# A change to a kernel

A Trainium2 kernel in raw Bass. Each change is traced through the code before it is run; then its result is given, and at the end why.

## The inputs

From the reference program:

~~~python
D_MODEL = 1024
BATCH = 1
SEQ = 1024
DEPTH = 2
CHUNK = 64
N_MIXERS = 2
N_A_LAYERS = (DEPTH + 1) // 2
N_B_LAYERS = DEPTH // 2
RMS_EPS = 1e-6
A_HEAD_DIM = 128
A_HEADS = D_MODEL // A_HEAD_DIM
A_SUB = 16
A_NSUB = CHUNK // A_SUB
B_HEAD_DIM = 64
B_Q_HEADS = D_MODEL // B_HEAD_DIM
B_KV_HEADS = 2
B_GROUP = B_Q_HEADS // B_KV_HEADS
B_KV_WIDTH = B_KV_HEADS * B_HEAD_DIM
WINDOW = 128
WINDOW_CHUNKS = WINDOW // CHUNK
B_IN_WIDTH = D_MODEL + 2 * B_KV_WIDTH + D_MODEL
kernel_name = "hybrid_hgrn2_swa_sink_alibi_sandwich"
_drawn_inputs = setup_inputs
def setup_inputs(seed: int = 0) -> dict:
    key = jax.random.key(seed)
    ks = jax.random.split(key, 12)
    s = D_MODEL ** -0.5
    return {
        "x": jax.random.normal(ks[0], (BATCH, SEQ, D_MODEL), jnp.float32),
        "norm_pre": 1.0 + 0.02 * jax.random.normal(ks[1], (DEPTH, D_MODEL), jnp.float32),
        "norm_post": 1.0 + 0.02 * jax.random.normal(ks[2], (DEPTH, D_MODEL), jnp.float32),
        "a_w_in": s * jax.random.normal(ks[3], (N_A_LAYERS, D_MODEL, 4 * D_MODEL), jnp.float32),
        "a_lb_logits": 0.5 * jax.random.normal(ks[4], (N_A_LAYERS, D_MODEL), jnp.float32),
        "a_norm": 1.0 + 0.02 * jax.random.normal(ks[5], (N_A_LAYERS, D_MODEL), jnp.float32),
        "a_w_out": s * jax.random.normal(ks[6], (N_A_LAYERS, D_MODEL, D_MODEL), jnp.float32),
        "b_w_in": s * jax.random.normal(ks[7], (N_B_LAYERS, D_MODEL, B_IN_WIDTH), jnp.float32),
        "b_sinks": 0.5 * jax.random.normal(ks[8], (N_B_LAYERS, B_Q_HEADS), jnp.float32),
        "b_w_out": s * jax.random.normal(ks[9], (N_B_LAYERS, D_MODEL, D_MODEL), jnp.float32),
    }
def setup_inputs(seed=0):
    import zlib
    import numpy as np
    out = dict(_drawn_inputs(seed))
    spreads = {}
    factors = {'a_norm': 2.851, 'b_sinks': 3.059}
    for name, (base, spread) in spreads.items():
        noise = np.random.default_rng([zlib.crc32(name.encode()), seed]).standard_normal(out[name].shape)
        drawn = base * np.exp(spread * noise) if base else spread * noise
        out[name] = __import__('jax').numpy.asarray(drawn.astype(out[name].dtype))
    for name, factor in factors.items():
        out[name] = (out[name] * factor).astype(out[name].dtype)
    return out
~~~

## The kernel

This version passes the check below. Parts that the changes do not touch are left out, as marked.

~~~python
from collections import namedtuple
import numpy as np
import concourse.bass as bass
from concourse import mybir
F32 = mybir.dt.float32
F32R = mybir.dt.float32r
I32 = mybir.dt.int32
ALU = mybir.AluOpType
ACT = mybir.ActivationFunctionType
AX_X = mybir.AxisListType.X
P = 128
D = 1024
T = 1024
KB = D // P
# ... lines 15 to 23 left out
HEADS = D // P
A_BLOCKS = 4
# ... lines 26 to 28 left out
NJ = 4
# ... lines 30 to 33 left out
FIRST_B = FIRST_A + A_BLOCKS * HEADS
EARLY = (HEADS - 1, 2 * (NJ - 1))
BLK_B = A_BLOCKS * HEADS
BLK_END = BLK_B + B_KV_BLOCKS + 4 * NJ
def build(nc, x, norm_pre, norm_post, a_w_in, a_lb_logits, a_norm, a_w_out, b_w_in, b_sinks,
# ... lines 39 to 51 left out
    lb_col = sb("lb_col", [P, HEADS])
    lb_tmp = sb("lb_tmp", [P, HEADS])
    log1mlb_col = sb("log1mlb_col", [P, HEADS])
    gn_col = sb("gn_col", [P, HEADS])
# ... lines 56 to 67 left out
    split_hi = sb("split_hi", [P, 2, KB, P], F32R)
    split_lo = sb("split_lo", [P, 2, KB, P], F32R)
# ... lines 70 to 136 left out
    names = """
# ... lines 138 to 143 left out
        hi_ready lo_ready block_done last_half out_w_hi out_w_even_lo out_w_odd_lo
# ... lines 145 to 151 left out
        update_done state_step o_done o_squared square_hi_ready square_lo_ready mean_done mean_logged rstd_ready o_scaled mixed_ready
        early_hi_ready early_lo_ready mix_hi_ready mix_lo_ready out_tile_done y_squared y_logged y_rms y_scaled x1_ready
# ... lines 154 to 159 left out
    S = namedtuple("Semaphores", names)(*(nc.alloc_semaphore(n) for n in names))
# ... lines 161 to 166 left out
    def low_part(layer, m):
        return (S.out_w_odd_lo if m % 2 else S.out_w_even_lo), 4 * layer + m // 2 + 1
# ... lines 169 to 171 left out
    def first(value):
        return isinstance(value, int) and value == 0
    def row_tile(dram, t):
        return dram[0, ds(t * P, P), :].rearrange("p (k n) -> p k n", k=KB)
    def mixed_tile(t):
        return mixed[:, :, ds(t * P, P)]
# ... lines 178 to 188 left out
    with nc.Block() as block:
        @block.sync
        def _(sp):
# ... lines 192 to 204 left out
            def out_weights(layer, w, w_raw_place):
                for m in range(KB):
                    half, k = m // 4, m % 4 * 2
                    if m == 0:
                        sp.wait_ge(S.last_half, (HEADS, HEADS + NJ)[layer])
                    elif half and k == 0:
                        sp.wait_ge(S.block_done, (BLK_B, BLK_END)[layer])
# ... lines 212 to 219 left out
            load(0, a_cols[:, :, ds(A_COLUMN[0], P)], FIRST_A)
            load_x(2)
            load(1, a_cols[:, :, ds(A_COLUMN[1], P)], FIRST_A + 1)
            load_x(3)
            a_head(0, 2)
            with sp.Fori(1, HEADS) as h:
                a_head(h)
            out_weights(0, a_w_out, woA_raw)
            load(0, b_cols[:, :, D:D + P], FIRST_B)
            load(1, b_cols[:, :, D + P:D + 2 * P], FIRST_B + 1)
            with sp.Fori(1, NJ + 1) as i:
                for j in range(4):
                    column = i * 2 * P + ((GATE_COLUMN if j < 2 else 0) + (j % 2) * P - 2 * P)
                    load(j % 2, b_cols[:, :, ds(column, P)], i * 4 + (FIRST_B - 2 + j))
            out_weights(1, b_w_out, woB_raw)
            tokens = slice((TB - 1) * P, T)
            for half in range(2):
                k = slice(half * KB // 2, (half + 1) * KB // 2)
                sp.wait_ge(S.x1_ready, 2 * TB + half)
                sp.dma_start(row_tile(out, TB - 1)[:, k], mixed[:, k, tokens]).then_inc(S.last_stored, 16)
            sp.wait_ge(S.last_stored, 32)
        @block.gpsimd
        def _(pool):
            pool.dma_start(ident[:], identity).then_inc(S.ident_loaded, 16)
            pool.dma_start(masks[:], score_masks).then_inc(S.const_loaded, 16)
            with nc.allow_non_contiguous_dma("columns of 1024 numbers"):
                pool.dma_start(lb_tmp[:], a_lb_logits[0].rearrange("(h p) -> p h", p=P))\
                    .then_inc(S.const_loaded, 16)
                pool.dma_start(gn_col[:], a_norm[0].rearrange("(h p) -> p h", p=P))\
                    .then_inc(S.const_loaded, 16)
                for blk in range(2):
                    pool.dma_start(sink[blk * DH:(blk + 1) * DH],
                                   b_sinks[0].rearrange("(j b e) -> b j e", j=NJ, b=2)[blk]
                                   .partition_broadcast(DH)).then_inc(S.const_loaded, 16)
            for t in range(X_SLOTS, TB):
                pool.wait_ge(S.in_scaled, t - X_SLOTS + 1)
                pool.dma_start(x_in[:, t % X_SLOTS], x[0, t * P:(t + 1) * P, :]).then_inc(x_in_loaded[t], 16)
            pool.memset(ones[:].bitcast(F32), 1.0 / P).then_inc(S.ones_set, 1)
# ... lines 258 to 267 stand in the diff
            pool.dma_start(gain_pre[:], gain_row(norm_pre, 1)).then_inc(S.gains_loaded, 16)
            def load_resid(source, layer, t, slot):
                pool.wait_ge(S.mix_lo_ready, t + (TB * layer + 1))
                if not (isinstance(t, int) and t + layer < 2):
                    pool.wait_ge(resid_loaded[slot], (t - slot) * 8 + 64 * layer)
                pool.dma_start(mixed_tile(t), row_tile(source, t)).then_inc(resid_loaded[slot], 16)
            def store(target, layer, t, stored):
                pool.wait_ge(S.x1_ready, t + (TB * layer + 1))
                pool.dma_start(row_tile(target, t), mixed_tile(t)).then_inc(stored, 16)
            for slot in range(2):
                load_resid(x, 0, slot, slot)
            with pool.Fori(1, TB // 2) as i:
                for slot in range(2):
                    load_resid(x, 0, i * 2 + slot, slot)
                    store(x1_store, 0, i * 2 + (slot - 2), S.resid_stored)
            for t in range(TB - 2, TB):
                store(x1_store, 0, t, S.resid_stored)
            pool.wait_ge(S.out_tile_done, TB)
            pool.memset(q_even[:], 0.0).then_inc(S.zeroB_set, 1)
            pool.memset(q_odd[:], 0.0).then_inc(S.zeroB_set, 1)
            pool.memset(k_band[:, 0, :], 0.0).then_inc(S.zeroB_set, 1)
            pool.memset(v_swap[:, 0, :], 0.0).then_inc(S.zeroB_set, 1)
            pool.wait_ge(S.h_turned, TB)
            pool.dma_start(bias[:], alibi).then_inc(S.bias_loaded, 16)
            pool.dma_start(gain_last[:], gain_row(norm_post, 1)).then_inc(S.gain_last_loaded, 16)
            pool.wait_ge(S.k_raw_ready, 1)
            for g in range(KV):
                for half in range(2):
                    pool.dma_start(k_both[half * DH:(half + 1) * DH, g, :], k_raw[g * DH:(g + 1) * DH, :])\
                        .then_inc(S.k_both_loaded, 16)
            pool.wait_ge(S.k_both_loaded, 16 * 4)
            pool.wait_ge(S.v_tok_ready, 1)
            pool.wait_ge(S.zeroB_set, 4)
            pool.tensor_copy(v_swap[0:DH], v_tok[0:DH]).then_inc(S.v_swap_ready, 1)
            pool.wait_ge(S.v_swap_ready, 1)
            pool.tensor_copy(v_swap[DH:P, 1:TB, :], v_tok[DH:P, 0:TB - 1, :]).then_inc(S.v_swap_ready, 1)
            pool.wait_ge(S.v_swap_ready, 2)
            def bands(g):
# ... lines 306 to 315 left out
                cols = slice(g * DH, (g + 1) * DH)
# ... lines 317 to 331 left out
        def _(pe):
# ... lines 333 to 340 left out
            def project(slot, half, h_hi, h_lo, rows=range(KB)):
                toks = slice(half * HALF, (half + 1) * HALF)
                for k in rows:
                    last = three_pass(proj_ps[slot][:, half, :], split_hi[:, slot, k, :], split_lo[:, slot, k, :],
# ... lines 345 to 361 left out
            for j in range(2):
                project(j, 1, hA_hi, hA_lo).then_inc(S.block_done, 1)
# ... lines 364 to 381 left out
            def updates(p):
                pe.wait_ge(S.val_tok_ready, p + 1)
                pe.wait_ge(S.k_dec_tok_ready, p + 1)
                for r in range(NPAIR - 1):
                    cols = slice(r * P, (r + 1) * P)
# ... lines 387 to 409 left out
            def outputs(p):
# ... lines 411 to 413 left out
                for r in range(NPAIR):
                    cols = slice(r * P, (r + 1) * P)
# ... lines 416 to 420 left out
            def means(p):
                pe.wait_ge(S.square_lo_ready, p + 1)
                for half in range(2):
                    toks = slice(half * HALF, (half + 1) * HALF)
# ... lines 425 to 427 left out
            def head_projections(h, between, first_block=0):
                free = ((S.gate_ready, 0), (S.val_ready, 0), (S.log_nf_ready, 1), (S.silu_q_ready, 1))
                for j in range(first_block, A_BLOCKS):
                    pe.wait_ge(S.lo_ready, h * A_BLOCKS + (j + 1))
                    sem, plus = free[j]
                    if plus or not first(h):
                        pe.wait_ge(sem, h + plus)
                    if j == 2:
                        pe.wait_ge(S.f_abs, h + 1)
                    for half in range(2):
                        last = project(j % 2, half, hA_hi, hA_lo)
                        if half == 1:
                            last.then_inc(S.block_done, 1)
# ... lines 441 to 447 left out
            with pe.Fori(1, HEADS) as h:
                head_projections(h, steps)
            last_head = HEADS - 1
            def early(t, half, *rows):
                early_rows(0, t, half, range(*rows))
            def out_rows(layer, slot, half, rows):
                w_hi, w_lo = ((woA_hi, woA_lo), (woB_hi, woB_lo))[layer]
                cols = slice(half * HALF, (half + 1) * HALF)
                for k in rows:
                    last = three_pass(proj_ps[slot][:, half, :], split_hi[:, slot, k, :], split_lo[:, slot, k, :],
                                      w_hi[:, k, cols], w_lo[:, k, cols], k == 0, k == KB - 1)
                return last
            def early_rows(layer, t, half, rows):
                if rows[0] == 0 and half == 0:
                    pe.wait_ge(S.early_lo_ready, 2 * layer + t + 1)
                    banks = (((S.gate_ready, HEADS),), ((S.val_ready, HEADS),),
                             ((S.q_even_ready, 2 * NJ - 1), (S.q_odd_ready, 2 * NJ - 1)),
                             ((S.q_even_ready, 2 * NJ), (S.q_odd_ready, 2 * NJ)))[2 * layer + t]
                    for sem, value in banks:
                        pe.wait_ge(sem, value)
                for k in rows:
# ... lines 469 to 488 left out
            early(0, 0, 5, EARLY[0])
# ... lines 490 to 493 left out
            early(0, 1, 4, EARLY[0])
            early(1, 0, 0, 3)
            means(last_head)
            early(1, 0, 3, EARLY[0])
            early(1, 1, 0, 4)
            pe.wait_ge(S.mix_lo_ready, 1)
            for half in range(2):
                last = out_rows(0, 0, half, range(EARLY[0], KB))
            last.then_inc(S.out_tile_done, 1)
            pe.wait_ge(S.mix_lo_ready, 2)
            out_rows(0, 1, 0, range(EARLY[0], KB))
# ... lines 505 to 520 left out
            for slot in range(2):
                project(slot, 1, hB_hi, hB_lo).then_inc(S.block_done, 1)
# ... lines 523 to 560 left out
            def step_projections(i, between):
                for j in range(4):
# ... lines 563 to 569 left out
                    else:
                        pe.wait_ge(S.gate_ready, i * 2 + (HEADS + j - 1))
                    for quarter in range(4):
                        rows = range(quarter % 2 * (KB // 2), (quarter % 2 + 1) * (KB // 2))
                        last = project(j % 2, quarter // 2, hB_hi, hB_lo, rows)
                        if quarter == 3:
                            last.then_inc(S.block_done, 1)
# ... lines 577 to 587 left out
            early_rows(1, 0, 0, range(2, EARLY[1]))
# ... lines 589 to 591 left out
            early_rows(1, 0, 1, range(2, EARLY[1] - 1))
            values_of(p, 0)
            early_rows(1, 0, 1, range(EARLY[1] - 1, EARLY[1]))
            turn_probs(p, 1)
            logits_of(p, 3)
            early_rows(1, 1, 0, range(EARLY[1]))
            values_of(p, 1)
            pe.wait_ge(S.mix_lo_ready, TB + 1)
            for half in range(2):
                pe.wait_ge(*low_part(1, half * 4 + 3))
                last = out_rows(1, 0, half, range(EARLY[1], KB))
# ... lines 603 to 605 left out
            out_rows(1, 1, 0, range(EARLY[1], KB))
# ... lines 607 to 615 left out
        def _(act):
            def exp_and_log():
                nc.scalar.preload_act_table_set("natural_log_exp_and_others")
            def inverse_rms(source, junk, col, squared, logged, ready, n, loaded):
                act.wait_ge(S.cols_set, 2)
                for sem, value in loaded:
                    act.wait_ge(sem, value)
# ... lines 623 to 629 left out
            def split_block(n, slot, free):
                act.wait_ge(raw_loaded[slot], (n - slot) * 8 + 16)
                if free is not None:
                    act.wait_ge(*free)
                nc.scalar.copy(split_hi[:, slot], w_raw[:, slot]).then_inc(S.hi_ready, 1)
            def split_out_weights(layer, m, raw, w_hi):
                act.wait_ge(out_w_loaded[m], 16 * layer + 16)
                nc.scalar.copy(out_part(w_hi, m), out_part(raw, m)).then_inc(S.out_w_hi, 1)
# ... lines 638 to 643 left out
            def high_in(t):
                act.wait_ge(S.in_turned, t + 1)
                nc.scalar.copy(hA_hi[:, :, ds(t * P, P)], mix_flat[t % 2].rearrange("p (k n) -> p k n", k=KB))\
# ... lines 647 to 661 left out
            def value_buffer(p):
                act.wait_ge(S.block_done, p * A_BLOCKS + A_BLOCKS)
                nc.scalar.copy(val[:], flat(proj_ps[1])).then_inc(S.val_ready, 1)
            def values_by_token(p):
                act.wait_ge(S.val_turned, p + 1)
                nc.scalar.copy(val[:], mix_flat[0]).then_inc(S.val_tok_ready, 1)
            def keys_by_token(p):
                act.wait_ge(S.k_dec_turned, p + 1)
                nc.scalar.copy(k_dec[:], mix_flat[1]).then_inc(S.k_dec_tok_ready, 1)
            def forget_gate(h):
                act.wait_ge(S.block_done, h * A_BLOCKS + 1)
# ... lines 673 to 689 left out
            def silu_query(h):
                act.wait_ge(S.block_done, h * A_BLOCKS + 2)
                if not first(h):
                    act.wait_ge(S.q_dec_ready, h)
                nc.scalar.activation(silu_q[:], flat(proj_ps[1]), ACT.Silu).then_inc(S.silu_q_ready, 1)
            def silu_gate(h):
                act.wait_ge(S.block_done, h * A_BLOCKS + 3)
                nc.scalar.activation(mixed[:, ds(h, 1), :].rearrange("p a n -> p (a n)"), flat(proj_ps[0]),
                                     ACT.Silu).then_inc(S.gate_ready, 1)
            def decays_near(h):
                act.wait_ge(S.d3_ready, h + 1)
                act.wait_ge(S.k_gate_ready, h + 1)
                nc.scalar.activation(tmp2[:], tmp1[:], ACT.Exp).then_inc(S.e3q_ready, 1)
                nc.scalar.activation(tmp1[:], tmp1[:], ACT.Exp, scale=-1.0).then_inc(S.e3k_ready, 1)
                act.wait_ge(S.d21_ready, h + 1)
                nc.scalar.activation(tmp3[:], tmp3[:], ACT.Exp).then_inc(S.e21_ready, 1)
            def decays_far(h):
                act.wait_ge(S.b_ready, h + 1)
                if not first(h):
                    act.wait_ge(S.k_dec_ready, h)
                nc.scalar.activation(chunk_decay[:], halves(b_cum)[:, :, :, CHUNK - 1], ACT.Exp)\
                    .then_inc(S.decay_ready, 1)
                act.wait_ge(S.q3_ready, h + 1)
                nc.scalar.activation(tmp2[:], b_cum[:], ACT.Exp).then_inc(S.eb_ready, 1)
                act.wait_ge(S.dq1_ready, h + 1)
                nc.scalar.activation(tmp1[:, 0:HALF], tmp1[:, 0:HALF], ACT.Exp).then_inc(S.eq1_ready, 1)
                act.wait_ge(S.dkd_ready, h + 1)
                nc.scalar.activation(tmp3[:], tmp3[:], ACT.Exp).then_inc(S.ekd_ready, 1)
            def keep_level0(p):
                act.wait_ge(S.level1_kept, p + 1)
                act.wait_ge(S.level0_done, p + 1)
                nc.scalar.copy(scores[0:CHUNK, :, CHUNK:P],
                               mix_ps[0][0:CHUNK, 0, :].rearrange("p (r c) -> p r c", c=CHUNK))\
                    .then_inc(S.level0_kept, 1)
            def square_output(p):
                act.wait_ge(S.o_done, p + 1)
                nc.scalar.activation(rstd[:], mix_flat[1], ACT.Square).then_inc(S.o_squared, 1)
                act.wait_ge(S.o_squared, p + 1)
                nc.scalar.copy(square_hi[:], rstd[:]).then_inc(S.square_hi_ready, 1)
            def inverse_head_rms(p):
                act.wait_ge(S.mean_done, p + 1)
# ... lines 731 to 736 stand in the diff
                    split_block(n, j % 2, (S.block_done, n - 1) if not (first(h) and j < 2) else None)
                if previous:
                    next_block(1)
                    value_buffer(h - 1)
                    values_by_token(h - 1)
                    keys_by_token(h - 1)
                next_block(2)
                forget_gate(h)
                next_block(3)
                if previous:
                    keep_level0(h - 1)
                silu_query(h)
                exp_and_log()
                if previous:
                    square_output(h - 1)
                decays_near(h)
                if previous:
# ... lines 754 to 759 stand in the diff
            head(0, False, True)
            with act.Fori(1, HEADS - 1) as h:
                head(h, True, True)
            head(HEADS - 1, True, False)
            last = HEADS - 1
# ... lines 765 to 775 stand in the diff
                nc.scalar.copy(split_hi[:, t, rows], mixed_tile(t)[:, rows]).then_inc(S.mix_hi_ready, 1)
# ... lines 777 to 783 stand in the diff
            split_early(0, 1, ((S.block_done, BLK_B),))
            weights_a(5, 6)
            keep_level0(last)
            weights_a(7)
            square_output(last)
            inverse_head_rms(last)
            def split_mixed(layer, t, slot, free):
                for sem, value in free:
                    act.wait_ge(sem, value)
                nc.scalar.copy(split_hi[:, slot], mixed_tile(t)).then_inc(S.mix_hi_ready, 1)
            def norm_y(layer, t, slot, buffer):
                loaded = [(S.out_tile_done, t + (TB * layer + 1))]
                if not (isinstance(t, int) and t < 2):
                    loaded.append((S.h_turned, t - 1) if layer == 0 else (S.x1_ready, t + (TB - 1)))
                inverse_rms(flat(proj_ps[slot]), buffer[:, slot], slot, S.y_squared, S.y_logged, S.y_rms,
                            t + (TB * layer + 1), loaded)
            def high_h(t, slot):
                act.wait_ge(S.h_turned, t + 1)
                nc.scalar.copy(hB_hi[:, :, ds(t * P, P)], mix_flat[slot].rearrange("p (k n) -> p k n", k=KB))\
                    .then_inc(S.h_hi_ready, 1)
            def norm_x1(t, slot):
                inverse_rms(mixed_tile(t), y_norm[:, slot].rearrange("p (k n) -> p k n", k=KB), 2 + slot,
                            S.x1_squared, S.x1_logged, S.x1_rms, t + 1, [(S.x1_ready, t + 1)])
            split_late(0, 0, (S.mixed_ready, HEADS))
            split_late(0, 1, (S.mixed_ready, HEADS))
            split_mixed(0, 2, 0, ((S.out_tile_done, 1),))
            norm_y(0, 0, 0, y_norm)
            norm_x1(0, 0)
            norm_y(0, 1, 1, y_norm)
            norm_x1(1, 1)
            with act.Fori(1, TB // 2 - 1) as i:
                for slot in range(2):
                    t = i * 2 + slot
                    split_mixed(0, t + 1, 1 - slot, ((S.out_tile_done, t),))
                    norm_y(0, t, slot, y_norm)
                    high_h(t - 2, slot)
                    norm_x1(t, slot)
            split_mixed(0, TB - 1, 1, ((S.out_tile_done, TB - 2),))
# ... lines 822 to 831 left out
            split_block(FIRST_B + 2, 0, (S.block_done, BLK_B + 1))
            nc.scalar.copy(k_raw[:], flat(proj_ps[0])).then_inc(S.k_raw_ready, 1)
            split_block(FIRST_B + 3, 1, (S.block_done, BLK_B + 2))
            nc.scalar.copy(v_raw[:], flat(proj_ps[1])).then_inc(S.v_raw_ready, 1)
            def next_blk(i, j):
                split_block(i * 4 + (FIRST_B + 2 + j), j % 2, (S.block_done, i * 4 + (BLK_B + j + 1)))
            def gate(i, blk):
                act.wait_ge(S.block_done, i * 4 + (BLK_B + 3 + blk))
# ... lines 840 to 842 left out
            def even_queries(i, blk):
                act.wait_ge(S.zeroB_set, 4)
                act.wait_ge(S.block_done, i * 4 + (BLK_B + 5 + blk))
# ... lines 846 to 860 left out
            def probs_by_key(p, c):
                act.wait_ge(S.probs_turned, p * 4 + (c + 1))
                nc.scalar.copy(probs_t[:].rearrange("p n e k -> p (n e k)"), mix_flat[1])\
                    .then_inc(S.probs_t_ready, 1)
            X, C = exp_logits, probs_by_key
            def step(i, previous, following):
                attend = (lambda *steps: [f(i - 1, c) for f, c in steps]) if previous else (lambda *steps: None)
                if previous:
                    next_blk(i, 1)
                    even_queries(i - 1, 1)
                attend((X, 0))
                next_blk(i, 2)
                attend((X, 1))
                gate(i, 0)
                exp_and_log()
                attend((C, 0), (X, 2))
                next_blk(i, 3)
                gate(i, 1)
                exp_and_log()
                attend((C, 1), (X, 3), (C, 2))
                if following:
                    next_blk(i, 4)
                even_queries(i, 0)
                attend((C, 3))
            def values_by_token_b():
                act.wait_ge(S.v_turned, 1)
                nc.scalar.copy(v_tok[:].rearrange("p t d -> p (t d)"), mix_flat[1]).then_inc(S.v_tok_ready, 1)
            values_by_token_b()
            step(0, False, True)
            with act.Fori(1, NJ - 1) as i:
                step(i, True, True)
            step(NJ - 1, True, False)
            last = NJ - 1
            def weights_b(*ms):
                for m in ms:
                    split_out_weights(1, m, woB_raw, woB_hi)
            weights_b(0, 1)
            even_queries(last, 1)
            split_early(1, 0, ((S.o_ready, 4 * (NJ - 1)), (S.block_done, BLK_END - 1)))
            weights_b(2, 3, 4, 5, 6)
# ... lines 901 to 912 stand in the diff
            split_mixed(1, 2, 0, ((S.out_tile_done, TB + 1), (S.o_ready, 4 * NJ - 2)))
            probs_by_key(last, 3)
            norm_y(1, 1, 1, y_last)
            split_mixed(1, 3, 1, ((S.out_tile_done, TB + 2),))
            norm_y(1, 2, 0, y_last)
            act.wait_ge(S.o_ready, 4 * NJ)
            with act.Fori(2, TB // 2) as i:
                split_mixed(1, i * 2, 0, ((S.out_tile_done, i * 2 + (TB - 1)),))
                norm_y(1, i * 2 - 1, 1, y_last)
                split_mixed(1, i * 2 + 1, 1, ((S.out_tile_done, i * 2 + TB),))
                norm_y(1, i * 2, 0, y_last)
            norm_y(1, TB - 1, 1, y_last)
        @block.vector
        def _(dve):
            v = nc.vector
            def split_block(n, slot):
                dve.wait_ge(S.hi_ready, n + 1)
                v.tensor_tensor(split_lo[:, slot], w_raw[:, slot], split_hi[:, slot].bitcast(F32), ALU.subtract)\
                    .then_inc(S.lo_ready, 1)
# ... lines 932 to 938 stand in the diff
            dve.wait_ge(S.keep_ones, 1)
            v.memset(chunks(scan_keep)[:, :, 0:1], 0.0).then_inc(S.keep_set, 1)
            dve.wait_ge(S.gain_in_loaded, 16)
            def scale_in(t):
                slot = t % 2
                dve.wait_ge(S.in_rms_ready, t + 1)
                v.scalar_tensor_tensor(x_scaled[:, slot], x_in[:, t % X_SLOTS], rms[:, slot:slot + 1], gain_in[:],
                                       ALU.mult, ALU.mult).then_inc(S.in_scaled, 1)
            def low_in(t):
                dve.wait_ge(S.in_hi_ready, t + 1)
                cols = slice(t * P, (t + 1) * P)
                v.tensor_tensor(hA_lo[:, :, cols], mix_flat[t % 2].rearrange("p (k n) -> p k n", k=KB),
                                hA_hi[:, :, cols].bitcast(F32), ALU.subtract).then_inc(S.in_lo_ready, 1)
            for t in range(TB):
                scale_in(t)
                if t in (1, 3):
                    split_block(t // 2, t // 2)
                if t:
                    low_in(t - 1)
            low_in(TB - 1)
            dve.wait_ge(S.const_loaded, 16 * 5)
            v.tensor_tensor(lb_tmp[:], lb_tmp[:], lb_tmp[:], ALU.subtract).then_inc(S.bound_shifted, 1)
            dve.wait_ge(S.bound_exped, 1)
            v.reciprocal(lb_col[:], lb_tmp[:]).then_inc(S.bound_inverse, 1)
            dve.wait_ge(S.bound_inverse, 1)
            v.tensor_tensor(lb_tmp[:], lb_tmp[:], lb_col[:], ALU.mult).then_inc(S.bound_prob, 1)
            dve.wait_ge(S.bound_prob, 1)
            v.tensor_tensor(lb_col[:], lb_tmp[:], lb_tmp[:], ALU.subtract).then_inc(S.bound_prob, 1)
            dve.wait_ge(S.bound_prob, 2)
            v.tensor_scalar(lb_col[:], lb_col[:], 0.0, None, ALU.max).then_inc(S.bound_ready, 1)
            v.tensor_scalar(sink[:], sink[:], -1.0, None, ALU.mult).then_inc(S.sinks_negated, 1)
            dve.wait_ge(S.zeros_set, 2)
            def keep(n, done, kept, p):
                dve.wait_ge(S.zeros_set, 2)
                if n:
                    dve.wait_ge(S.level3_kept, p + 1)
                dve.wait_ge(done, p + 1)
                mask = masks[:, n:n + 1, :].broadcast_to([P, NPAIR, P])
# ... lines 977 to 994 left out
            def forget_gate(h):
                f = flat(proj_ps[0])
                dve.wait_ge(S.block_done, h * A_BLOCKS + 1)
# ... lines 998 to 1000 left out
                v.scalar_tensor_tensor(b_cum[:], f, 0.0, tmp1[:], ALU.min, ALU.subtract)\
                    .then_inc(S.log_f_ready, 1)
                dve.wait_ge(S.log_f_ready, h + 1)
                v.tensor_tensor(tmp2[:], b_cum[:], f, ALU.subtract).then_inc(S.log_nf_ready, 1)
# ... lines 1005 to 1012 left out
            def distances(h):
                dve.wait_ge(S.b_ready, h + 1)
                v.tensor_tensor(subs(tmp1), b_subs, b_subs[:, :, 0:1].broadcast_to([P, T // SUB, SUB]),
                                ALU.subtract).then_inc(S.d3_ready, 1)
                v.tensor_tensor(tmp3[:, 0:HALF].rearrange("p (n c) -> p n c", c=SUB),
                                b_quads[:, :, 1, 0:1].broadcast_to([P, T // SUB // 2, SUB]), b_quads[:, :, 0, :],
                                ALU.subtract)
                v.tensor_tensor(tmp3[:, HALF:T].rearrange("p (n c) -> p n c", c=HC),
                                b_chunks[:, :, HC:HC + 1].broadcast_to([P, NCH, HC]), b_chunks[:, :, 0:HC],
                                ALU.subtract).then_inc(S.d21_ready, 1)
            def near_operands(h):
# ... lines 1024 to 1031 left out
                v.tensor_tensor(tmp1[:, 0:HALF].rearrange("p (n c) -> p n c", c=HC), b_chunks[:, :, HC:CHUNK],
                                b_chunks[:, :, HC:HC + 1].broadcast_to([P, NCH, HC]), ALU.subtract)\
# ... lines 1034 to 1046 left out
                v.tensor_tensor(chunks(tmp3), b_chunks[:, :, CHUNK - 1:CHUNK].broadcast_to([P, NCH, CHUNK]), b_chunks,
                                ALU.subtract).then_inc(S.dkd_ready, 1)
            def far_operands(h):
                dve.wait_ge(S.eq1_ready, h + 1)
                v.tensor_tensor(q1[:], chunks(silu_q)[:, :, HC:CHUNK],
                                tmp1[:, 0:HALF].rearrange("p (n c) -> p n c", c=HC), ALU.mult)\
                    .then_inc(S.q1_ready, 1)
                dve.wait_ge(S.decay_ready, h + 1)
                v.tensor_tensor(pair_decay[:], chunk_decay[:, :, 0], chunk_decay[:, :, 1], ALU.mult)\
                    .then_inc(S.pair_decay_ready, 1)
                dve.wait_ge(S.eb_ready, h + 1)
                if not first(h):
                    dve.wait_ge(S.level0_done, h)
                sq, eb, kg, ekd = halves(silu_q), halves(tmp2), halves(k_gate), halves(tmp3)
                v.tensor_tensor(q_dec_b[:], sq[:, :, 1, :], eb[:, :, 1, :], ALU.mult).then_inc(S.q_dec_b_ready, 1)
                dve.wait_ge(S.ekd_ready, h + 1)
                v.tensor_tensor(k_dec_a[:], kg[:, :, 0, :], ekd[:, :, 0, :], ALU.mult).then_inc(S.k_dec_a_ready, 1)
                if not first(h):
                    dve.wait_ge(S.mean_done, h)
                v.tensor_tensor(halves(q_dec)[:, :, 0, :], sq[:, :, 0, :], eb[:, :, 0, :], ALU.mult)
                dve.wait_ge(S.q_dec_b_ready, h + 1)
                v.tensor_tensor(halves(q_dec)[:, :, 1, :], q_dec_b[:],
                                chunk_decay[:, :, 0:1].broadcast_to([P, NPAIR, CHUNK]), ALU.mult)\
                    .then_inc(S.q_dec_ready, 1)
                v.tensor_tensor(halves(k_dec)[:, :, 1, :], kg[:, :, 1, :], ekd[:, :, 1, :], ALU.mult)
                dve.wait_ge(S.k_dec_a_ready, h + 1)
                v.tensor_tensor(halves(k_dec)[:, :, 0, :], k_dec_a[:],
                                chunk_decay[:, :, 1:2].broadcast_to([P, NPAIR, CHUNK]), ALU.mult)\
                    .then_inc(S.k_dec_ready, 1)
            def square_low(p):
                dve.wait_ge(S.square_hi_ready, p + 1)
                v.tensor_tensor(square_lo[:], rstd[:], square_hi[:].bitcast(F32), ALU.subtract)\
                    .then_inc(S.square_lo_ready, 1)
            def norm_and_gate(p):
                dve.wait_ge(S.rstd_ready, p + 1)
                v.tensor_tensor(rstd[:], mix_flat[1], rstd[:], ALU.mult).then_inc(S.o_scaled, 1)
                dve.wait_ge(S.o_scaled, p + 1)
                dve.wait_ge(S.gate_ready, p + 1)
# ... lines 1085 to 1090 stand in the diff
                    split_block(n + 1, 1)
                    keep(0, S.level3_done, S.level3_kept, h - 1)
                    states(h - 1)
                split_block(n + 2, 0)
                forget_gate(h)
                if previous:
                    keep(1, S.level2_done, S.level2_kept, h - 1)
                    keep_level1(h - 1)
                cumulate(h)
                split_block(n + 3, 1)
                distances(h)
                if previous:
                    square_low(h - 1)
                near_operands(h)
                if previous:
# ... lines 1106 to 1122 stand in the diff
                v.tensor_tensor(split_lo[:, t, rows], mixed_tile(t)[:, rows], split_hi[:, t, rows].bitcast(F32),
# ... lines 1124 to 1139 stand in the diff
                dve.wait_ge(S.mix_hi_ready, t + (TB * layer + 1))
                v.tensor_tensor(split_lo[:, slot], mixed_tile(t), split_hi[:, slot].bitcast(F32), ALU.subtract)\
                    .then_inc(S.mix_lo_ready, 1)
            def add_y(layer, t, slot, buffer, gain):
                n = t + (TB * layer + 1)
                dve.wait_ge(S.y_rms, n)
                v.scalar_tensor_tensor(buffer[:, slot], flat(proj_ps[slot]), rms[:, slot:slot + 1], gain[:],
                                       ALU.mult, ALU.mult).then_inc(S.y_scaled, 1)
                dve.wait_ge(S.y_scaled, n)
                dve.wait_ge(resid_loaded[slot], (t - slot) * 8 + (64 * layer + 16))
                scaled = buffer[:, slot].rearrange("p (k n) -> p k n", k=KB)
                parts = 2 if isinstance(t, int) and t + TB * layer == 2 * TB - 1 else 1
                for part in range(parts):
                    k = slice(part * KB // parts, (part + 1) * KB // parts)
                    v.tensor_tensor(mixed_tile(t)[:, k], scaled[:, k], mixed_tile(t)[:, k], ALU.add)\
                        .then_inc(S.x1_ready, 1)
            def low_h(t, slot):
                dve.wait_ge(S.h_hi_ready, t + 1)
                cols = ds(t * P, P)
                v.tensor_tensor(hB_lo[:, :, cols], mix_flat[slot].rearrange("p (k n) -> p k n", k=KB),
                                hB_hi[:, :, cols].bitcast(F32), ALU.subtract).then_inc(S.h_lo_ready, 1)
            def scale_h(t, slot):
                dve.wait_ge(S.x1_rms, t + 1)
                v.scalar_tensor_tensor(y_norm[:, slot].rearrange("p (k n) -> p k n", k=KB), mixed_tile(t),
                                       rms[:, 2 + slot:3 + slot], gain_pre[:].rearrange("p (k n) -> p k n", k=KB),
                                       ALU.mult, ALU.mult).then_inc(S.h_scaled, 1)
            split_late(0, 0)
            split_late(0, 1)
            dve.wait_ge(S.gains_loaded, 32)
            split_mixed(0, 2, 0)
            add_y(0, 0, 0, y_norm, gain_post)
            scale_h(0, 0)
            add_y(0, 1, 1, y_norm, gain_post)
            scale_h(1, 1)
            with dve.Fori(1, TB // 2 - 1) as i:
                for slot in range(2):
                    t = i * 2 + slot
                    split_mixed(0, t + 1, 1 - slot)
# ... lines 1178 to 1195 left out
            def odd_queries(i, blk):
                dve.wait_ge(S.zeroB_set, 4)
                dve.wait_ge(S.block_done, i * 4 + (BLK_B + 5 + blk))
# ... lines 1199 to 1202 left out
            def shift(p, c):
# ... lines 1204 to 1216 left out
                rows = neg_max[:, buf].rearrange("p (n e) -> p n e", e=2)
                neg_sinks = sink[:, ds(p, 1), :].broadcast_to([P, 4, 2])
                v.scalar_tensor_tensor(rows, rows, -1.0, neg_sinks, ALU.mult, ALU.min).then_inc(S.max_ready, 1)
                dve.wait_ge(S.max_ready, n)
                v.tensor_tensor(sink_exp[:, buf].rearrange("p (n e) -> p n e", e=2), rows, neg_sinks, ALU.subtract)\
# ... lines 1222 to 1227 left out
                dve.wait_ge(S.sum_ready, n)
                v.reciprocal(row_sum[:, buf], row_sum[:, buf]).then_inc(S.inverse_ready, 1)
                dve.wait_ge(S.inverse_ready, n)
                v.tensor_tensor(by_row, by_row, row_sum[:, buf].unsqueeze(2).broadcast_to([P, 8, P]), ALU.mult)\
                    .then_inc(S.probs_ready, 1)
            def gate_output(p, c):
                dve.wait_ge(S.pv_done, p * 4 + (c + 1))
                dve.wait_ge(S.gate_ready, p * 2 + (HEADS + 2))
                for blk in range(2):
                    dst = mixed[:, ds(p * 2 + blk, 1), 4 * CHUNK * c:4 * CHUNK * (c + 1)]\
                        .rearrange("p a (n q) -> p (a n) q", q=CHUNK)
                    src = mix_ps[1][:, 0, :].rearrange("p (n b q) -> p n b q", b=2, q=CHUNK)[:, :, blk, :]
                    last = v.tensor_tensor(dst, src, dst, ALU.mult)
                last.then_inc(S.o_ready, 1)
            M, N, G = shift, normalise, gate_output
            def step(i, previous, following):
                attend = (lambda *steps: [f(i - 1, c) for f, c in steps]) if previous else (lambda *steps: None)
                n = i * 4 + (FIRST_B + 2)
                if previous:
                    split_block(n + 1, 1)
                    odd_queries(i - 1, 1)
                attend((M, 0), (M, 1), (N, 0))
                split_block(n + 2, 0)
                attend((M, 2), (N, 1), (G, 0))
                split_block(n + 3, 1)
                attend((M, 3), (G, 1), (N, 2), (N, 3), (G, 2))
                if following:
                    split_block(n + 4, 0)
                odd_queries(i, 0)
                if following:
                    attend((G, 3))
            step(0, False, True)
            with dve.Fori(1, NJ - 1) as i:
                step(i, True, True)
            step(NJ - 1, True, False)
            last = NJ - 1
            def weights_b(m):
# ... lines 1265 to 1282 stand in the diff
            shift(last, 3)
            gate_output(last, 1)
            normalise(last, 3)
            gate_output(last, 2)
            dve.wait_ge(S.gain_last_loaded, 16)
            add_y(1, 0, 0, y_last, gain_last)
            split_mixed(1, 2, 0)
            gate_output(last, 3)
            add_y(1, 1, 1, y_last, gain_last)
            split_mixed(1, 3, 1)
            add_y(1, 2, 0, y_last, gain_last)
            with dve.Fori(2, TB // 2) as i:
                split_mixed(1, i * 2, 0)
                add_y(1, i * 2 - 1, 1, y_last, gain_last)
                split_mixed(1, i * 2 + 1, 1)
                add_y(1, i * 2, 0, y_last, gain_last)
            add_y(1, TB - 1, 1, y_last, gain_last)
def shape_constants():
    c = np.arange(P)[:, None]
    q = np.arange(P)[None, :]
    same = c // CHUNK == q // CHUNK
    c_sub, q_sub = c % CHUNK // SUB, q % CHUNK // SUB
    near = same & (c_sub == q_sub) & (c <= q)
    middle = same & (q_sub % 2 == 1) & (c_sub == q_sub - 1)
    score_masks = np.stack([near, middle], axis=1).astype(np.int32)
    heads = KV * 8
    slopes = (2.0 ** (-8.0 * np.arange(1, heads + 1, dtype=np.float32) / heads)).astype(np.float32)
    alibi = np.zeros((2, CHUNK, NJ, 2, 2, 2, CHUNK), np.float32)
    query = np.arange(CHUNK)[:, None]
    key = np.arange(CHUNK)[None, :]
    for odd_chunk in range(2):
        for half in range(2):
            own = half == odd_chunk
            dist = np.abs(query + (0 if own else CHUNK) - key).astype(np.float32)
            for blk in range(2):
                for j in range(NJ):
                    for e in range(2):
                        alibi[blk, :, j, odd_chunk, e, half, :] = -slopes[4 * j + 2 * blk + e] * dist
# ... lines 1321 to 1336 left out
~~~

## The check

Each version is built for the chip and then run in the instruction-level simulator with its race detector on. The run must end, and the outputs must be finite and agree with the reference within bounds. A version can fail by a data race, a semaphore race, a deadlock, NaN or inf, wrong values, a read of memory that it has not written, or a refusal by the build. The simulator fills memory that was never written with NaN and refuses most reads of bytes that still belong to an earlier tile. The race detector takes semaphore waits and drains, with what follows from them, as order. Queue order serves between TensorE's matmuls and transposes, except in the row-tile case below; on another engine it does not order a compute instruction's write after an earlier compute instruction's read, whatever the distance. It also counts as data races, when nothing orders them, two engines on one PSUM bank and 32-partition quadrant, reads included; two matmuls from different row tiles of one tiling mode into one bank and quadrant; and two Pool instructions in which different Q7 cores both read or both write the same 16 partitions, the cores being counted from each operand's start partition. A wait on an engine's compute instruction covers its earlier compute instructions. Most reads of SBUF or PSUM bytes last written under another tensor's name are refused, padding included.

## Change 1, to the kernel above

~~~diff
--- before.py
+++ after.py
@@ -258,10 +258,10 @@
             for t in (k2, scores):
                 pool.memset(t[:], 0.0).then_inc(S.zeros_set, 1)
             def low_weights(layer, raw, w_hi, w_lo):
-                for m in range(1, KB, 2):
+                for m in range(0, KB, 2):
                     pool.wait_ge(S.out_w_hi, KB * layer + m + 1)
                     pool.tensor_tensor(out_part(w_lo, m), out_part(raw, m), out_part(w_hi, m).bitcast(F32),
-                                       ALU.subtract).then_inc(S.out_w_odd_lo, 1)
+                                       ALU.subtract).then_inc(S.out_w_even_lo, 1)
             low_weights(0, woA_raw, woA_hi, woA_lo)
             pool.wait_ge(S.mixed_ready, HEADS)
             pool.dma_start(gain_post[:], gain_row(norm_post, 0)).then_inc(S.gains_loaded, 16)
@@ -731,6 +731,11 @@
                 nc.scalar.activation(rstd[:], mix_flat[0], ACT.Ln, bias=eps_col[:]).then_inc(S.mean_logged, 1)
                 act.wait_ge(S.mean_logged, p + 1)
                 nc.scalar.activation(rstd[:], rstd[:], ACT.Exp, scale=-0.5).then_inc(S.rstd_ready, 1)
+            def split_early(layer, t, free):
+                for sem, value in free:
+                    act.wait_ge(sem, value)
+                rows = slice(0, EARLY[layer])
+                nc.scalar.copy(split_hi[:, t, rows], mixed_tile(t)[:, rows]).then_inc(S.early_hi_ready, 1)
             def head(h, previous, following):
                 def next_block(j):
                     n = h * A_BLOCKS + j
@@ -754,6 +759,8 @@
                     inverse_head_rms(h - 1)
                 if following:
                     next_block(4)
+                else:
+                    split_early(0, 0, ((S.mixed_ready, HEADS - 1), (S.block_done, BLK_B - 1)))
                 silu_gate(h)
                 exp_and_log()
                 decays_far(h)
@@ -765,11 +772,6 @@
             def weights_a(*ms):
                 for m in ms:
                     split_out_weights(0, m, woA_raw, woA_hi)
-            def split_early(layer, t, free):
-                for sem, value in free:
-                    act.wait_ge(sem, value)
-                rows = slice(0, EARLY[layer])
-                nc.scalar.copy(split_hi[:, t, rows], mixed_tile(t)[:, rows]).then_inc(S.early_hi_ready, 1)
             def split_late(layer, t, done):
                 act.wait_ge(*done)
                 rows = slice(EARLY[layer], KB)
@@ -777,7 +779,6 @@
             weights_a(0)
             value_buffer(last)
             weights_a(1)
-            split_early(0, 0, ((S.mixed_ready, HEADS - 1), (S.block_done, BLK_B - 1)))
             values_by_token(last)
             keys_by_token(last)
             weights_a(2, 3, 4)
@@ -901,12 +902,12 @@
             exp_logits(last, 0)
             exp_logits(last, 1)
             probs_by_key(last, 0)
+            weights_b(7)
             split_early(1, 1, ((S.block_done, BLK_END),))
             exp_logits(last, 2)
             split_late(1, 0, (S.o_ready, 4 * NJ - 3))
             split_late(1, 1, (S.o_ready, 4 * NJ - 3))
             probs_by_key(last, 1)
-            weights_b(7)
             exp_logits(last, 3)
             probs_by_key(last, 2)
             norm_y(1, 0, 0, y_last)
@@ -932,7 +933,7 @@
             def split_out_weights(layer, m, raw, w_hi, w_lo):
                 dve.wait_ge(S.out_w_hi, KB * layer + m + 1)
                 v.tensor_tensor(out_part(w_lo, m), out_part(raw, m), out_part(w_hi, m).bitcast(F32), ALU.subtract)\
-                    .then_inc(S.out_w_even_lo, 1)
+                    .then_inc(S.out_w_odd_lo, 1)
             v.memset(eps_col[:], EPS).then_inc(S.cols_set, 1)
             v.memset(one_col[:], 1.0).then_inc(S.cols_set, 1)
             v.memset(scan_keep[:], 1.0).then_inc(S.keep_ones, 1)
@@ -1085,6 +1086,11 @@
                 row = mixed[:, ds(p, 1), :].rearrange("p a n -> p (a n)")
                 v.scalar_tensor_tensor(row, rstd[:], gn_col[:, ds(p, 1)], row, ALU.mult, ALU.mult)\
                     .then_inc(S.mixed_ready, 1)
+            def split_early(layer, t):
+                dve.wait_ge(S.early_hi_ready, 2 * layer + t + 1)
+                rows = slice(0, EARLY[layer])
+                v.tensor_tensor(split_lo[:, t, rows], mixed_tile(t)[:, rows], split_hi[:, t, rows].bitcast(F32),
+                                ALU.subtract).then_inc(S.early_lo_ready, 1)
             def head(h, previous, following):
                 n = h * A_BLOCKS
                 if previous:
@@ -1106,17 +1112,14 @@
                     norm_and_gate(h - 1)
                 if following:
                     split_block(n + 4, 0)
+                else:
+                    split_early(0, 0)
                 far_operands(h)
             head(0, False, True)
             with dve.Fori(1, HEADS - 1) as h:
                 head(h, True, True)
             head(HEADS - 1, True, False)
             last = HEADS - 1
-            def split_early(layer, t):
-                dve.wait_ge(S.early_hi_ready, 2 * layer + t + 1)
-                rows = slice(0, EARLY[layer])
-                v.tensor_tensor(split_lo[:, t, rows], mixed_tile(t)[:, rows], split_hi[:, t, rows].bitcast(F32),
-                                ALU.subtract).then_inc(S.early_lo_ready, 1)
             def split_late(layer, t):
                 dve.wait_ge(S.mix_hi_ready, TB * layer + t + 1)
                 rows = slice(EARLY[layer], KB)
@@ -1124,16 +1127,15 @@
                                 ALU.subtract).then_inc(S.mix_lo_ready, 1)
             def weights_a(m):
                 split_out_weights(0, m, woA_raw, woA_hi, woA_lo)
-            weights_a(0)
-            split_early(0, 0)
-            weights_a(2)
+            weights_a(1)
             keep(0, S.level3_done, S.level3_kept, last)
             states(last)
-            weights_a(4)
+            weights_a(3)
             keep(1, S.level2_done, S.level2_kept, last)
-            weights_a(6)
+            weights_a(5)
             keep_level1(last)
             split_early(0, 1)
+            weights_a(7)
             square_low(last)
             norm_and_gate(last)
             def split_mixed(layer, t, slot):
@@ -1265,18 +1267,18 @@
                 split_out_weights(1, m, woB_raw, woB_hi, woB_lo)
             odd_queries(last, 1)
             gate_output(last - 1, 3)
-            weights_b(0)
             split_early(1, 0)
-            weights_b(2)
             shift(last, 0)
-            weights_b(4)
-            weights_b(6)
+            weights_b(1)
+            weights_b(3)
+            weights_b(5)
             normalise(last, 0)
             shift(last, 1)
             shift(last, 2)
             normalise(last, 1)
             gate_output(last, 0)
             split_early(1, 1)
+            weights_b(7)
             split_late(1, 0)
             split_late(1, 1)
             normalise(last, 2)
~~~

### Trace

1. The hunks, in order.
- Pool `low_weights`: `range(1, KB, 2)` becomes `range(0, KB, 2)`, so Pool makes low parts 0, 2, 4, 6 of both layers and increments `out_w_even_lo`.
- ACT: `split_early` is defined before `head`. In `head(7)` it is called before `silu_gate`; the later call after `weights_a(1)` goes. Touches `split_hi[:, 0, 0:7]`, `early_hi_ready`.
- ACT: `weights_b(7)` moves ahead of `split_early(1, 1)`. Touches `woB_hi` part 7, `out_w_hi`.
- DVE `split_out_weights` increments `out_w_odd_lo`.
- DVE: `split_early` is defined earlier and called in `head(7)` before `far_operands`. Touches `split_lo[:, 0, 0:7]`, `early_lo_ready`.
- DVE layer 0: parts 1, 3, 5, 7 replace 0, 2, 4, 6; part 7 follows `split_early(0, 1)`.
- DVE layer 1: parts 1, 3, 5 follow `shift(last, 0)`; part 7 follows `split_early(1, 1)`.

2. Do the counters still mean what PE waits for? `low_part(layer, m)` gives odd or even and `4 * layer + m // 2 + 1`. Layer 0 on Pool: m=0,2,4,6 take `out_w_even_lo` to 1,2,3,4, as asked. DVE: m=1,3,5,7 take `out_w_odd_lo` to 1,2,3,4. Layer 1 gives 5 to 8 on each. In both layers each semaphore has one incrementing engine and parts ascend. No part is made twice or missed, and the renaming appears in both producers. Closed by `m // 2 + 1`.

3. Is the source of each low part ready? Pool waits `out_w_hi >= KB * layer + m + 1`, which is 1 for part 0 and 9 for part 0 of layer 1. ACT produces high parts in order 0 to 7 in both layers (0; 1; 2,3,4; 5,6; 7, then 0,1; 2 to 6; 7). The count therefore names the part. Pool's operands are SBUF tensors of the kind it already subtracts; no PSUM is involved.

4. Is `split_hi` slot 0 free at the new place? In head 7 the blocks are 28 to 31, with slots 0,1,0,1. The last user of slot 0 is block 30. Its completion takes `block_done` to 31, and the call waits `(S.block_done, BLK_B - 1)` = 31. Block 31 uses slot 1. Since `next_block(4)` is absent in head 7, nothing else fills slot 0. DVE's write of `split_lo[:, 0]` waits `early_hi_ready >= 1`, which ACT gives only after that same `block_done`, so the PE reads of block 30 are ordered before it. Closed.

5. Is the data of `mixed` ready? `EARLY[0]` is 7, so rows 0 to 6 are read. Row 6 is written by `norm_and_gate(6)`, raising `mixed_ready` to 7, and ACT waits `HEADS - 1` = 7. `silu_gate(7)` writes row 7 only, so it does not meet the read. DVE's read of row 6 follows its own write through `mixed_ready`, ACT, `early_hi_ready`: a semaphore path, not queue order. Pool's residual load into tile 0 waits `mix_lo_ready >= 1`, which comes from the later `split_late(0, 0)`. Closed.

6. Does the new ACT wait close a cycle? ACT in `head(7)` now waits for `norm_and_gate(6)` before `silu_gate(7)`. That step needs `rstd_ready` 7, produced by `inverse_head_rms(6)`, earlier on ACT in the same head, and `gate_ready` 7 from `silu_gate(6)`. DVE first passes `near_operands(7)`, which uses results of `decays_near(7)`, also earlier on ACT. Some waits inside `near_operands` are left out. The printed ones for `decays_far` results (`eq1_ready`, `decay_ready`, `eb_ready`, `ekd_ready`) stand in `far_operands`, after the new DVE split. ACT issues that split before `decays_far`, so DVE waiting on `early_hi_ready` is not waiting behind itself. Block 30 on PE needs `lo_ready` 31, given by `split_block(n + 2, 0)` earlier. No cycle.

7. PE's consumer: `early_rows(0, 0, 0, ...)` waits `early_lo_ready >= 1` and `gate_ready` 8. The bank `proj_ps[0]` is still protected by `gate_ready`, although the split is ready sooner. The increments keep the order (0,0), (0,1), (1,0), (1,1).

8. Layer 0: can PE wait on an odd part that DVE cannot reach? Part 1 comes right after `far_operands(7)`; ACT gives `out_w_hi` 2 after `value_buffer(7)`, which needs only `block_done` 32. Part 3 now stands behind `keep(0)` and `states(7)`. Row 6 of half 0 belongs to part 3, used by `early(0, 0, 5, 7)`. The PE steps before that call are left out. Part 5 stands behind `keep(1)`, and the first PE use of half 1 rows 2 and 3 is hidden as well. Parts 4 and 6 stood at the same DVE positions formerly, which bounds half 1's start and row 4 but not part 3. No printed line shows `updates(7)` or level 2 placed after the consuming call; this remains the residual risk.

9. Part 7 on DVE waits `out_w_hi` 8. ACT gives it after `keep_level0(7)`, which waits `level1_kept` 8 and `level0_done` 8. DVE ran `keep_level1(7)` two lines earlier. PE uses part 7 (row 6, half 1) in `early(0, 1, 4, 7)`, before `means(7)`. DVE's part 7 stands before `square_low(7)`, so it does not wait for `square_output`. The same ACT prerequisite always applied to part 7; what DVE adds, `keep_level1` and the earlier split, is already under it. Closed.

10. Layer 1. DVE's `split_early(1, 0)` now needs no low part first. Parts 1, 3, 5 come after `shift(last, 0)`; ACT makes high parts up to 6 before `exp_logits(last, 0)`, so DVE does not hold ACT. PE needs part 1 at `early_rows(1, 0, 0, range(2, 6))`, so `logits_of(last, 0)` must be issued earlier; that line is left out. `values_of(p, 0)` follows soon in the printed text, with only three hidden lines and one early call between, which suits chunk 0's logits being issued already.

11. Part 7 of layer 1: ACT makes it after `probs_by_key(last, 0)`, before `split_early(1, 1)`. DVE waits for it after its own `split_early(1, 1)`, whose `early_hi_ready` is later on ACT, so the high part exists. PE waits `low_part(1, 7)` only after `mix_lo_ready` 9, which DVE raises in `split_late(1, 0)`, after part 7. `gate_output(last, 0)` before it needs `values_of(p, 0)`, whose preceding PE rows use parts 5 and 6: DVE has passed 5, and 6 depends on Pool and ACT only. Closed.

12. Could Pool's write of `woA_lo` part 0 meet a DVE access? Pool no longer follows `far_operands(7)` for this part. The placement of `woA_lo` is left out. Pool formerly wrote part 1, also after only an ACT count, and `out_part` gives both the same column half with different rows. No printed alias overlaps DVE's last operands, so nothing is shown to race.

13. Weighing: the counters, slots and `mixed` data close on printed lines. The riskiest new access is the early write of `split_hi[:, 0, 0:7]`, closed by `(S.block_done, BLK_B - 1)` and `(S.mixed_ready, HEADS - 1)`. What remains is a possible deadlock through hidden PE order for parts 1, 3 and 5, or hidden placement. The forecast is a pass.

Verdict before the run: it passes the check (chance of passing: 77 in 100).

### Result

The version passed the check.

## Why change 1 passed

A near version deadlocked:

~~~text
DeadlockException: Deadlock detected!
simulate(): machine quiescent with 36 timeline(s) still parked — deadlock:
  core 0 I-2202: parked on SemWait { wait: SyncWait { sync_type: semaphore, id: 146, ant_name: Some("out_w_odd_lo"), wait_mode: sem_ge_imm, wait_value: Some(7), wait_reg: None }, receive_overhead_ns: 29 }
  core 0 I-257: parked on SemWait { wait: SyncWait { sync_type: semaphore, id: 222, ant_name: Some("x1_ready"), wait_mode: sem_ge_imm, wait_value: Some(16), wait_reg: None }, receive_overhead_ns: 0 }
[cut]
~~~

From that version to this one:

~~~diff
--- before.py
+++ after.py
@@ -1271,4 +1271,5 @@
             shift(last, 0)
             weights_b(1)
+            weights_b(3)
             weights_b(5)
             normalise(last, 0)
@@ -1278,5 +1279,4 @@
             gate_output(last, 0)
             split_early(1, 1)
-            weights_b(3)
             weights_b(7)
             split_late(1, 0)
~~~

The riskiest place is DVE's layer 1 list. `low_part` names a part by a count alone: PE waits `4 * layer + m // 2 + 1` on `out_w_odd_lo`, so 5, 6, 7, 8 stand for parts 1, 3, 5, 7. For each count to name its part the parts must be finished in ascending order, and the third increment, which brings the count to part 5's value, must come before DVE waits on work that PE does after needing it. Here `weights_b(1)`, `weights_b(3)`, `weights_b(5)` precede `normalise(last, 0)`.

In the near version `weights_b(3)` stood after `gate_output(last, 0)`. Part 5 then raised the count only to 6. The message shows a wait for 7, which is part 5's value. By row arithmetic PE needs it at `early_rows(1, 0, 1, range(2, EARLY[1] - 1))`, rows 2 to 4 of half 1; the wait's own line is left out, so this call is the likely one. It stands before `values_of(p, 0)`. `gate_output(last, 0)` waits `pv_done` 13, likely from that `values_of`, so DVE could not reach the third increment.

The kernel before the change had even parts 0, 2, 4, 6 on DVE, all before `normalise(last, 0)`, and odd parts on Pool in ascending order. The rule comes from the code; the message confirms the stuck value.

On a chip. No chip run of this version is shown, and a pass in the simulator leaves that open.

The trace in hindsight. The forecast was right. Steps 2, 10 and 11 decided it: ascending parts, parts 1, 3 and 5 ahead of `normalise(last, 0)`, and "DVE has passed 5" before `gate_output(last, 0)`. Step 11 did not say that part 3's increment is also needed for the wait on part 5; step 2's ascending order supplies it. Step 8 rested on left-out PE lines, step 10 partly so, step 12 on the unseen placement of `woA_lo`, and step 6 on unseen waits in `near_operands`. The pass settles these doubts for the simulated run: no deadlock from parts 1, 3 and 5, and no race on `woA_lo`.

To carry over. When producers of counted parts are moved between engines or reordered, check for each consumer wait that the increment bringing the count to its value is that part's own. Check also that every increment up to it is issued before the producer waits on anything the consumer does later.
